# A change to a kernel

A Trainium2 kernel in Tile for eight cores. Each change is traced through the code before it is run; then its result is given, and at the end why.

## The inputs

From the reference program:

~~~python
D_MODEL = 1024
BATCH = 1
SEQ = 512
DEPTH = 2
CHUNK = 64
N_HEADS_M = 4
DH_M = 256
W_M = N_HEADS_M * DH_M
CONV_W = 4
N_HEADS_A = 8
DH_A = 128
W_A = N_HEADS_A * DH_A
N_HEADS_IDX = 8
DH_IDX = 64
IDX_W_SCALE = (N_HEADS_IDX ** -0.5) * (DH_IDX ** -0.5)
TOPK_MAX = 256
Q_BLOCK = 128
D_FF = 2816
ROPE_THETA = 10000.0
EPS = 1e-6
NEG = -1e30
FORGET_BIAS_LO = 3.0
FORGET_BIAS_HI = 6.0
SPLITS = (W_M, W_M, W_M, W_M, N_HEADS_M, N_HEADS_M, W_A, DH_A, DH_A,
          N_HEADS_IDX * DH_IDX, N_HEADS_IDX, DH_IDX, D_MODEL, D_MODEL)
N_IN = sum(SPLITS)
OFF_F = 4 * W_M + N_HEADS_M
kernel_name = 'hybrid_mlstm_dsa_sandwich_block'
_drawn_inputs = setup_float32
def setup_float32(seed: int = 0) -> dict:
    key = jax.random.key(0)
    ks = jax.random.split(key, 16)
    def nrm(k, shape, scale):
        return jax.random.normal(k, shape, jnp.float32) * scale
    def gain(k, shape):
        return 1.0 + 0.05 * jax.random.normal(k, shape, jnp.float32)
    b_in = nrm(ks[6], (DEPTH, N_IN), 0.02)
    b_in = b_in.at[:, OFF_F:OFF_F + N_HEADS_M].add(
        jnp.linspace(FORGET_BIAS_LO, FORGET_BIAS_HI, N_HEADS_M, dtype=jnp.float32))
    return {
        'x': nrm(ks[0], (BATCH, SEQ, D_MODEL), 1.0),
        'norm_mix_pre': gain(ks[1], (DEPTH, D_MODEL)),
        'norm_mix_post': gain(ks[2], (DEPTH, D_MODEL)),
        'norm_ffn_pre': gain(ks[3], (DEPTH, D_MODEL)),
        'norm_ffn_post': gain(ks[4], (DEPTH, D_MODEL)),
        'w_in': nrm(ks[5], (DEPTH, D_MODEL, N_IN), D_MODEL ** -0.5),
        'b_in': b_in,
        'conv_qk': nrm(ks[7], (DEPTH, CONV_W, 2 * W_M), CONV_W ** -0.5),
        'norm_mlstm_head': gain(ks[8], (DEPTH, W_M)),
        'norm_idx_k': gain(ks[9], (DEPTH, DH_IDX)),
        'w_branch_mlstm': nrm(ks[10], (DEPTH, W_M, D_MODEL), W_M ** -0.5),
        'w_branch_attn': nrm(ks[11], (DEPTH, W_A, D_MODEL), W_A ** -0.5),
        'w_out': nrm(ks[12], (DEPTH, D_MODEL, D_MODEL), D_MODEL ** -0.5),
        'w_ffn_gate': nrm(ks[13], (DEPTH, D_MODEL, D_FF), D_MODEL ** -0.5),
        'w_ffn_up': nrm(ks[14], (DEPTH, D_MODEL, D_FF), D_MODEL ** -0.5),
        'w_ffn_down': nrm(ks[15], (DEPTH, D_FF, D_MODEL), D_FF ** -0.5),
    }
def setup_float32(seed=0):
    import zlib
    import numpy as np
    out = dict(_drawn_inputs(seed))
    spreads = {}
    factors = {}
    for name, (base, spread) in spreads.items():
        noise = np.random.default_rng([zlib.crc32(name.encode()), seed]).standard_normal(out[name].shape)
        drawn = base * np.exp(spread * noise) if base else spread * noise
        out[name] = __import__('jax').numpy.asarray(drawn.astype(out[name].dtype))
    for name, factor in factors.items():
        out[name] = (out[name] * factor).astype(out[name].dtype)
    return out
def setup_inputs():
    return {k: jnp.asarray(v).astype(jnp.bfloat16) for k, v in setup_float32(0).items()}
~~~

## The kernel

This version passes the check below. Parts that the changes do not touch are left out, as marked.

~~~python
import contextlib
import math
import numpy as np
import ml_dtypes
import concourse.bass as bass
from concourse import mybir
from concourse.replica_groups import get_cc_xor_peer_info
BF = mybir.dt.bfloat16
F32 = mybir.dt.float32
ALU = mybir.AluOpType
ACTF = mybir.ActivationFunctionType
AX = mybir.AxisListType
G8 = [list(range(8))]
S = 512
DEPTH = 2
EPS = 1e-6
NEG = -1e30
OFF_MQ, OFF_MK, OFF_MV, OFF_MO = 0, 1024, 2048, 3072
OFF_IF = 4096
OFF_AQ = 4104
OFF_AK = 5128
OFF_GM = 5968
KVW = 840
IDX_W_SCALE = (8 ** -0.5) * (64 ** -0.5)
C8 = ("core_a", "core_b", "hbm")
CH = [q * 2 + j for j in range(2) for q in range(4)]
def input_shard_spec():
    return {
        "x": (None, C8, None),
        "w_ffn_gate": (None, None, C8),
        "w_ffn_up": (None, None, C8),
        "w_ffn_down": (None, C8, None),
    }
def _rope_table(dim):
    half = dim // 2
    inv = 10000.0 ** (-np.arange(half, dtype=np.float32) / np.float32(half))
    ang = np.arange(S, dtype=np.float32)[:, None] * inv[None, :].astype(np.float32)
    c, s = np.cos(ang).astype(np.float32), np.sin(ang).astype(np.float32)
    return np.concatenate([c, c], 1), np.concatenate([-s, s], 1)
def kernel(tc, ins, outs):
# ... lines 41 to 62 left out
    NB = bf_np.shape[1]
# ... lines 64 to 74 left out
    with (
# ... lines 76 to 78 left out
        tc.sbuf_pool(name="work", bufs=1) as tp,
        tc.psum_pool(name="ps", bufs=5) as pp,
        tc.psum_pool(name="pst", bufs=2) as pt,
        tc.psum_pool(name="psw", bufs=1) as pw,
    ):
        def psum(name, shape=(128, 512)):
            return pp.tile(list(shape), F32, name=name, tag="acc")
        def psum_t(shape, dt, name):
            return pt.tile(shape, dt, name=name, tag="tr")
        def f32w(name, shape=(128, 512)):
            return tp.tile(list(shape), F32, name=name, tag="f32w", bufs=4)
        tiles_of, dgs_of = {}, {}
        def small(name, shape, dt=F32, bufs=2):
            tiles_of[name] = t_ = tp.tile(list(shape), dt, name=name, tag=name, bufs=bufs)
            return t_
        def act_set(name):
            tc.keep_in_program_order(nc.scalar.preload_act_table_set(name))
        def warm(n, w=384):
            for _ in range(n):
                tc.keep_in_program_order(nc.tensor.matmul(idle[:, 0:w], lhsT=EYE, rhs=bc[:, 0:w], start=True, stop=True))
        EXP_SET = "exp_and_others"
        class InOrder:
            def __init__(self, eng):
                self.eng, self.last = eng, None
            def __getattr__(self, name):
                def issue(*a, **k):
                    with contextlib.ExitStack() as st:
                        if self.last is not None:
                            st.enter_context(tc.issue_after(self.last))
                        r = getattr(self.eng, name)(*a, **k)
                    self.last = r.ins
                    return r
                return issue
        pool, stream = InOrder(nc.gpsimd), InOrder(nc.sync)
        MANUAL = {mybir.EngineType.PE, mybir.EngineType.Activation, mybir.EngineType.DVE}
        LN_SET, RSQ_SET, SILU_SET = "natural_log_exp_and_others", "abs_reciprocal_sqrt_and_small", "silu_and_others"
        def exchange(dst, src, pattern, gather, stream):
            with tc.collective(replica_groups=G8, shared_outs=[dst], sems=1, stream=stream) as cc:
                (recv,) = cc.sems
                kw = dict(repeat=pattern) if gather else dict(rearrange=pattern)
                cc.remote_dma_broadcast_einops(dst, src, remote_sem=recv, **kw)
                cc.wait_inc(recv, 16, acquire=[dst])
        def pair_exchange(dst, src, stream):
            with tc.collective(replica_groups=G8, shared_outs=[dst], sems=1, stream=stream) as cc:
                (recv,) = cc.sems
                for arm in tc.SwitchCoreId([mybir.EngineType.Pool], n=128):
                    peer = get_cc_xor_peer_info(arm.logical, 1, node_id_4=arm.node_id_4)
                    cc.remote_dma(dst, src, remote_sem=recv, pid=peer.peer_pid, routing_id=peer.peer_routing_id, dma_engine_mask=peer.peer_dma_mask)
                cc.wait_inc(recv, 16, acquire=[dst])
        def load(dst, src):
            stream.dma_start(out=dst, in_=src)
        def load_cols(dst, src, step):
            for k in range(0, dst.shape[1], step):
                load(dst[:, k:k + step, :], src[:, k:k + step, :])
        x_in = tp.tile([64, 1024], BF, name="x_in", tag="f32w", bufs=4)
        load(x_in[:], ins["x"][0])
        bc = cp.tile([128, NB], BF, name="bc")
        blk = lambda i: bc[:, i * 128:(i + 1) * 128]
        EYE, ONES1024, ONES, ONES256, HEYE = (blk(i) for i in range(5))
        SEL = [blk(5), blk(6)]
        ROLL = blk(7)
        CAT, SAT = bc[:, 1024:1536], bc[:, 1536:2048]
        nc.scalar.dma_start(out=bc[:, 0:384], in_=bf_d[:, 0:384])
        idle = pw.tile([128, 512], F32, name="idle", tag="idle")
        grow = cp.tile([48, 128], BF, name="grow")
        rope = cp.tile([128, 384], F32, name="rope")
        CI, SI, CA, SA = rope[:, 0:64], rope[:, 64:128], rope[:, 128:256], rope[:, 256:384]
        nik_all = cp.tile([64, DEPTH, 64], BF, name="nik_all")
# ... lines 147 to 150 left out
        brow = cp.tile([1, DEPTH, KVW + 8], BF, name="brow")
        nc.scalar.dma_start(out=grow[0:16, :], in_=ins["norm_mix_pre"][:, :].rearrange("l (c p) -> (l c) p", p=128))
        fc = cp.tile([128, 576], F32, name="fc")
        gpost = cp.tile([128, DEPTH, 256], BF, name="gpost")
        TOKQ = fc[:, 448:576]
        EYEF, SELQ, TRIM, SWAP = fc[:, 0:128], fc[:, 128:192], fc[:, 192:320], fc[:, 320:448]
        NORMS = ("norm_mix_pre", "norm_ffn_pre", "norm_ffn_post")
        def indexer_weights(l):
            wl = ins["w_in"][l].rearrange("(k p) c -> p k c", p=128)
            w_kv = wp.tile([128, 8, KVW + 8], BF, name="w_kv")
            load_cols(w_kv[:, :, 256:KVW], wl[:, :, OFF_AK + 256:OFF_AK + KVW], 1)
            load(w_kv[:, :, KVW:KVW + 8], wl[:, :, OFF_IF:OFF_IF + 8])
            return w_kv
        w_kv0 = indexer_weights(0)
        load(brow[:, :, 0:KVW], ins["b_in"][:, OFF_AK:OFF_AK + KVW].unsqueeze(0))
        load(brow[:, :, KVW:KVW + 8], ins["b_in"][:, OFF_IF:OFF_IF + 8].unsqueeze(0))
        ones_row = bc[0:1, 256:384]
        sel = cp.tile([4, 129], F32, name="sel")
        adm = cp.tile([128, 256], F32, name="adm")
        selb = cp.tile([4, 128], BF, name="selb")
        kcs = cp.tile([64, DEPTH, 128], F32, name="kcs")
        NP = 30
        prow = cp.tile([32, 128], BF, name="prow")
        pcol = cp.tile([128, NP], F32, name="pcol")
        gcol = cp.tile([128, 48], F32, name="gcol")
        PR = {}
        epsc = cp.tile([128, 1], F32, name="epsc")
        nc.vector.memset(epsc[:], EPS)
        l16 = cp.tile([128, 1], F32, name="l16")
        nc.vector.memset(l16[:], math.log(16.0))
        leps = cp.tile([128, 1], F32, name="leps")
        nc.vector.memset(leps[:], math.log(EPS / 2))
        ones4 = cp.tile([4, 1], F32, name="ones4")
        nc.vector.memset(ones4[:], 1.0)
        def key_tables(l_, eng):
            n_ = nik_all[:, l_, :]
            eng.tensor_tensor(out=kcs[:, l_, 0:64], in0=CI[0:64], in1=n_, op=ALU.mult)
            eng.tensor_tensor(out=kcs[:, l_, 64:96], in0=SI[0:64, 0:32], in1=n_[:, 32:64], op=ALU.mult)
            eng.tensor_tensor(out=kcs[:, l_, 96:128], in0=SI[0:64, 32:64], in1=n_[:, 0:32], op=ALU.mult)
        pid = nc.sync.partition_id()
        def more_constants():
            load(fc[:, 0:192], f32_d[:, 0:192])
            load(rope[0:64, 128:384], rope_d[bass.ds(pid * 64, 64), 128:384])
# ... lines 194 to 225 left out
        def param_cols():
            ppr = psum_t([128, NP], BF, "ppr")
            nc.tensor.transpose(ppr[:], prow[0:NP, :], EYE[0:NP, 0:NP])
            nc.scalar.copy(out=pcol[:], in_=ppr[:])
        nmh = cp.tile([128, DEPTH], BF, name="nmh")
        gcol0 = cp.tile([128, 16], F32, name="gcol0")
        def gain_cols(dst, n, copy=nc.vector.tensor_copy):
            pg_ = psum_t([128, n], BF, "pgc")
            nc.tensor.transpose(pg_[:], grow[0:n, :], EYE[0:n, 0:n])
            copy(out=dst[:].rearrange("p (n j q) -> p n j q", j=2, q=4), in_=pg_[:].rearrange("p (n q j) -> p n j q", j=2, q=4))
        def gain(i, l):
            r = i * 16 + l * 8
            src = gcol0 if i == 0 else gcol
            return src[:, r:r + 8].unsqueeze(2).broadcast_to([128, 8, 32])
        def col(*key):
            return pcol[:, PR[key]:PR[key] + 1]
        xT = [ap.tile([128, 8, 32], F32, name=f"xT{hf}") for hf in range(2)]
        px = psum_t([128, 8, 64], BF, "px")
        for kk in range(8):
            nc.tensor.transpose(px[:, kk, :], x_in[:, CH[kk] * 128:(CH[kk] + 1) * 128], EYE[0:64, 0:64])
        for hf in range(2):
# ... lines 247 to 249 left out
        def square(src, hf):
            sq = small(f"sq{hf}", [128, 8, 32], BF, 1)
            nc.scalar.activation(out=sq[:], in_=src, func=ACTF.Square)
            return sq
        def inv_rms(sq, hf):
            pr = psum_t([128, 32], F32, "pr")
            for kk in range(8):
                nc.tensor.matmul(pr[:], lhsT=ONES1024, rhs=sq[:, kk, :], start=kk == 0, stop=kk == 7)
            rs = small(f"rs{hf}", [128, 32], F32, 1)
            nc.scalar.activation(out=rs[:], in_=pr[:], func=ACTF.Abs_reciprocal_sqrt, bias=epsc[:])
            return rs[:].unsqueeze(1).broadcast_to([128, 8, 32])
        def norm_in(zT, hf, g_post):
            sq = square(zT, hf)
            zg = small(f"zg{hf}", [128, 8, 32], F32, 1)
            nc.vector.tensor_tensor(out=zg[:], in0=zT, in1=g_post, op=ALU.mult)
            return zg, sq
        def norm_add(zg, sq, hf, dst):
            rs = inv_rms(sq, hf)
            nc.vector.tensor_tensor(out=zg[:], in0=zg[:], in1=rs, op=ALU.mult)
            nc.vector.tensor_tensor(out=dst, in0=xT[hf][:], in1=zg[:], op=ALU.add)
        def rope_apply(dst, src, Ct, St, n, d, P0, P1, name, eng=nc.vector):
            h = d // 2
            a = tp.tile([128, n, d], F32, name=f"ra{name}", tag=f"ra{n}_{d}")
            b = tp.tile([128, n, d], F32, name=f"rb{name}", tag=f"rb{n}_{d}")
            P = P1 - P0
            cb = Ct[P0:P1].unsqueeze(1).broadcast_to([P, n, d])
            eng.tensor_tensor(out=a[P0:P1], in0=src, in1=cb, op=ALU.mult)
            s1 = St[P0:P1, 0:h].unsqueeze(1).broadcast_to([P, n, h])
            s2 = St[P0:P1, h:d].unsqueeze(1).broadcast_to([P, n, h])
            eng.tensor_tensor(out=b[P0:P1, :, 0:h], in0=src[:, :, h:d], in1=s1, op=ALU.mult)
            eng.tensor_tensor(out=b[P0:P1, :, h:d], in0=src[:, :, 0:h], in1=s2, op=ALU.mult)
            eng.tensor_tensor(out=dst, in0=a[P0:P1], in1=b[P0:P1], op=ALU.add)
        hT = ap.tile([128, 8, 64], BF, name="hT")
        hTlo = ap.tile([128, 8, 64], BF, name="hTlo")
        def layer_pre(l, hf, h_all, zT_fn=None, g_post=None):
            hp_ = ap.tile([128, 8, 32], BF, name=f"hp{hf}")
# ... lines 286 to 306 left out
        def gathered(name):
            return ap.tile([128, 2, 8, 8, 32], BF, name=name, tag="h_all")
        act_set(RSQ_SET)
        h_all = gathered("h_all0")
        pre = [layer_pre(0, hf, h_all) for hf in range(2)]
        for hf in (0, 1, 0, 1):
            next(pre[hf], None)
        for l in range(DEPTH):
# ... lines 315 to 320 left out
            w_m = wp.tile([128, 8, 512], BF, name="w_m", tag="w_m")
            def load_m(i, o):
                load_cols(w_m[:, :, i * 128:(i + 1) * 128], wl[:, :, bass.ds(o + pid * 128, 128)], 2)
# ... lines 324 to 326 left out
            w_ag = wp.tile([128, 8, 384], BF, name="w_ag", tag="w_ag")
            w_aq, w_g = w_ag[:, :, 0:128], w_ag[:, :, 128:384]
            w_bm, w_ba, w_o = (wp.tile([128, 8, 1024], BF, name=n_) for n_ in ("w_bm", "w_ba", "w_o"))
            def load_square(w_, src):
                for k in range(8):
                    for c in range(2):
                        load(w_[:, k, c * 512:(c + 1) * 512], src[l, k * 128:(k + 1) * 128, c * 512:(c + 1) * 512])
            def load_early():
                load_m(1, OFF_MK)
                load_cols(w_aq, wl[:, :, bass.ds(OFF_AQ + pid * 128, 128)], 2)
            def load_late():
                if l == 0:
                    late_constants(1)
                load_m(2, OFF_MV)
                if l == 0:
                    late_constants(2)
                load_m(3, OFF_MO)
                for i in range(2):
                    load_cols(w_g[:, :, i * 128:(i + 1) * 128], wl[:, :, bass.ds(OFF_GM + i * 1024 + pid * 128, 128)], 2)
            def load_squares():
                load_square(w_ba, ins["w_branch_attn"])
                load_square(w_bm, ins["w_branch_mlstm"])
            def load_ffn():
                w_f2 = wp.tile([128, 8, 704], BF, name="w_f2", tag="w_m")
                w_fg, w_fu = w_f2[:, :, 0:352], w_f2[:, :, 352:704]
                load_cols(w_fg, ins["w_ffn_gate"][l].rearrange("(k p) c -> p k c", p=128), 1)
                load_cols(w_fu, ins["w_ffn_up"][l].rearrange("(k p) c -> p k c", p=128), 1)
                w_fd = wp.tile([128, 3, 1024], BF, name="w_fd", tag="w_ag")
                for kt in range(3):
                    r = 128 if kt < 2 else 96
                    for c in range(2):
                        load(w_fd[:r, kt, c * 512:(c + 1) * 512], ins["w_ffn_down"][l, kt * 128:kt * 128 + r, c * 512:(c + 1) * 512])
                return w_f2, w_fd
            if l > 0:
                load_squares()
                load_m(0, OFF_MQ)
                load_early()
            def own_mm(dst, w, c0, c1, n, idx=False):
                srcs = [hT] + ([hTlo] if (hp and idx) else [])
                for si, src in enumerate(srcs):
                    for kk in range(8):
                        for g, c in enumerate((c0, c1)):
                            nc.tensor.matmul(dst[g * 64:(g + 1) * 64], lhsT=src[:, kk, :], rhs=w[:, CH[kk], c:c + n], start=si == 0 and kk == 0, stop=False)
                for g, c in enumerate((c0, c1)):
                    nc.tensor.matmul(dst[g * 64:(g + 1) * 64], lhsT=ones_row[:, 0:64], rhs=brow[0:1, l, c:c + n], start=False, stop=True)
            def proj(name, w, c0, ps_=None, k0=0, k1=8):
                ps_ = ps_ or psum(name)
                for kk in range(k0, k1):
                    nc.tensor.matmul(ps_[:], lhsT=w[:, CH[kk], c0:c0 + 128], rhs=h_all[:, :, :, kk, :], start=kk == 0, stop=kk == 7)
                return ps_[:].rearrange("p (h r t) -> p h r t", h=2, t=32)
            def nat(t_):
                return t_.rearrange("p (r h t) -> p h r t", h=2, t=32)
            qkT = ap.tile([128, 2, 2, 512], BF, name="qkT", tag="qkT")
            pres = {}
            def conv_weights(l_, i):
                dg = small(f"dg{i}", [128, 4, 128], BF, 1)
                for j in range(4):
                    c_ = col(("cq", "ck")[i], l_, j)
                    if l_ == 0:
                        nc.scalar.activation(out=dg[:, j, :], in_=EYE, func=ACTF.Copy, scale=c_)
                    else:
                        pool.tensor_scalar_mul(out=dg[:, j, :], in0=EYE, scalar1=c_)
                dgs_of[l_, i] = dg
            def qk_evac(i, pq):
                pre = small("pre", [128, 516], BF)
                nc.gpsimd.memset(pre[:, 0:4], 0.0)
                nc.scalar.activation(out=nat(pre[:, 4:516]), in_=pq, func=ACTF.Identity, bias=col(("mq", "mk")[i], l, 0))
                pres[i] = pre
            def qk_conv(i):
                dg, pre = dgs_of[l, i], pres[i]
                pc = psum("pc")
                for j in range(4):
                    nc.tensor.matmul(pc[:], lhsT=dg[:, j, :], rhs=pre[:, 1 + j:513 + j], start=j == 0, stop=j == 3)
                nc.scalar.activation(out=qkT[:, 0, i, :], in_=pc[:], func=ACTF.Silu)
# ... lines 401 to 427 left out
            ki4 = tp.tile([64, 4, 64], BF, name="ki4")
# ... lines 429 to 440 left out
            NK = 2 if hp else 1
# ... lines 442 to 444 left out
            kip = tp.tile([128, 2, 64], BF, name="kip")
            nc.scalar.copy(out=kip[:, 0:NK], in_=ptk[:, 0:NK])
            kv_all = ap.tile([128, 4, 8, 64], BF, name="kv_all", tag="kv_all")
# ... lines 448 to 459 left out
            if hp:
                qir = tp.tile([128, 4, 64], F32, name="qir", tag="qir")
                rope_apply(qir[:], piq[:, 0:256].rearrange("p (n d) -> p n d", n=4), CI, SI, 4, 64, 0, 128, "qi")
                qi2 = tp.tile([128, 4, 2, 64], BF, name="qi2")
                nc.vector.tensor_copy(out=qi2[:, :, 0, :], in_=qir[:])
                nc.vector.tensor_tensor(out=qi2[:, :, 1, :], in0=qir[:], in1=qi2[:, :, 0, :], op=ALU.subtract)
            else:
                qi2 = tp.tile([128, 2, 2, 64], BF, name="qi2")
# ... lines 468 to 471 left out
            wsel = tp.tile([128, 4, 64], F32 if hp else BF, name="wsel")
# ... lines 473 to 479 left out
            if_all = ap.tile([4, 2, 8, 64], F32, name="if_all", tag="if_all")
            exchange(if_all[:], ifp[:], "R p j t -> S p j R t", True, "if")
            NQ = qi2.shape[1]
            qiT = tp.tile([128, 4, 128], BF, name="qiT")
            pqi = psum_t([128, 4, 128], BF, "pqi")
            for j in range(NQ):
                nc.tensor.transpose(pqi[:, j, :], qi2[:, j, :, :], EYE)
            nc.scalar.copy(out=qiT[:, 0:NQ], in_=pqi[:, 0:NQ])
            bo2 = small("bo2", [128, 5])
            def half_biases():
                pool.tensor_scalar_mul(out=bo2[:, 4:5], in0=col("aq", l, 0), scalar1=128 ** -0.5)
                pool.tensor_scalar_mul(out=bo2[:, 0:1], in0=col("mo", l, 0), scalar1=0.5)
                pool.tensor_scalar_mul(out=bo2[:, 2:3], in0=col("gm", l, 0), scalar1=0.5)
                pool.tensor_scalar_mul(out=bo2[:, 3:4], in0=col("ga", l, 0), scalar1=0.5)
            if l > 0:
                half_biases()
            def key_value():
                pkv = psum("pkv")
                own_mm(pkv[:, 0:128], w_kv, 0, 128, 128)
                return pkv
            def key_rope(pkv):
                kf = tp.tile([64, 128], F32, name="kf", tag="qir")
                nc.scalar.copy(out=kf[:], in_=pkv[0:64, 0:128])
                kv_tok = tp.tile([128, 128], BF, name="kv_tok")
                nc.scalar.copy(out=kv_tok[64:128, :], in_=pkv[64:128, 0:128])
                rope_apply(kv_tok[0:64, :].unsqueeze(1), kf[:].unsqueeze(1), CA, SA, 1, 128, 0, 64, "k", pool)
                return kv_tok
            if l > 0:
                kv_tok = key_value()
            if l == 0:
                kv_tok = key_rope(key_value())
            rowA = ap.tile([4, 2, 512], F32, name="rowA", tag="zp0")
            rowM = ap.tile([4, 512], F32, name="rowM", tag="em")
            rowC = ap.tile([4, 2, 512], BF, name="rowC")
            ir = if_all[:, 0, :, :].rearrange("p r t -> p (r t)")
            fr = if_all[:, 1, :, :].rearrange("p r t -> p (r t)")
            nc.vector.tensor_tensor_scan(out=rowA[:, 0, :], data0=ones4[:, 0:1].broadcast_to([4, 512]), data1=fr, initial=0.0, op0=ALU.mult, op1=ALU.add)
            nc.vector.tensor_tensor_scan(out=rowM[:], data0=fr, data1=ir, initial=0.0, op0=ALU.add, op1=ALU.max)
            def decay_rows():
                pool.tensor_tensor(out=rowC[:, 0, :], in0=rowM[:], in1=rowA[:, 0, :], op=ALU.subtract)
                pool.tensor_tensor(out=rowA[:, 1, :], in0=ir, in1=rowA[:, 0, :], op=ALU.subtract)
            def floor_rows():
                pool.tensor_tensor(out=rowM[:], in0=rowA[:, 0, :], in1=rowC[:, 0, :], op=ALU.add)
            kiA = ki_all[:, 0, :, :].rearrange("p r t -> p (r t)")
            kiB = ki_all[:, 1, :, :].rearrange("p r t -> p (r t)")
            psS = psum("psS")
            rls = []
            def head_sum(j):
                for kh in range(2):
                    nc.tensor.matmul(psS[kh * 64:(kh + 1) * 64, 0:256], lhsT=wsel[:, j, :], rhs=rls[j][:, kh * 256:(kh + 1) * 256], start=j == 0, stop=j == 3)
            for j in range(4):
                psc = psum("psc")
                if hp:
                    nc.tensor.matmul(psc[:], lhsT=qiT[:, j, :], rhs=kiA, start=True, stop=False)
                    nc.tensor.matmul(psc[:], lhsT=qiT[:, j, :], rhs=kiB, start=False, stop=True)
                else:
                    rr = slice((j % 2) * 64, (j % 2) * 64 + 64)
                    nc.tensor.matmul(psc[:], lhsT=qiT[rr, j // 2, :], rhs=kiA[rr], start=True, stop=True)
                rl = f32w("rl") if hp else tp.tile([128, 512], BF, name="rl", tag="f32w", bufs=4)
                nc.scalar.activation(out=rl[:], in_=psc[:], func=ACTF.Relu)
                rls.append(rl)
                if hp and j >= 2:
                    head_sum(j - 2)
            if hp:
                head_sum(2)
                head_sum(3)
            else:
                pkv = key_value()
                head_sum(0)
                head_sum(1)
                head_sum(2)
                head_sum(3)
                kv_tok = key_rope(pkv)
            act_set(SILU_SET)
            sc = ap.tile([128, 256], F32, name="sc")
            nc.vector.tensor_tensor(out=sc[:], in0=psS[:, 0:256], in1=adm[:], op=ALU.add)
            wk = ap.tile([128, 256], F32, name="wk")
            top = ap.tile([128, 128], F32, name="top")
# ... lines 558 to 563 left out
            if l == 0:
                param_cols()
                half_biases()
                pool.tensor_copy(out=selb[:], in_=sel[:, 0:128])
                conv_weights(0, 0)
            pq0 = proj("pq", w_m, 0)
            qk_evac(0, pq0)
            if l == 0:
                conv_weights(0, 1)
            decay_rows()
            pq1 = proj("pq", w_m, 128)
            qk_evac(1, pq1)
            kvp = tp.tile([128, 2, 64], BF, name="kvp")
            ptv = psum_t([128, 2, 64], BF, "ptv")
            nc.tensor.transpose(ptv[:], kv_tok[:], EYE)
            nc.scalar.copy(out=kvp[:], in_=ptv[:])
            exchange(kv_all[:, 0:2], kvp[:], "R p j t -> S p j R t", True, "kv")
            kT = kv_all[:, 0, :, :].rearrange("p r t -> p (r t)")
            pM = psum("pM")
            nc.tensor.matmul(pM[:], lhsT=selb[:], rhs=rowC[:, 0, :], start=True, stop=True)
            qk_conv(0)
            Mb = ap.tile([128, 512], F32, name="Mb", tag="Mb")
            nc.scalar.activation(out=Mb[:], in_=pM[:], func=ACTF.Identity, bias=l16[:])
            Md = ap.tile([128, 4, 128], F32, name="Md", tag="Md")
# ... lines 588 to 590 left out
            act_set(EXP_SET)
            paq = proj("paq", w_aq, 0)
            aqb = tp.tile([128, 512], BF, name="aqb", tag="aqb")
            nc.scalar.activation(out=nat(aqb[:]), in_=paq, func=ACTF.Identity, scale=128 ** -0.5, bias=bo2[:, 4:5])
            pa = psum_t([128, 4], F32, "pa")
            for t in range(4):
                nc.tensor.matmul(pa[:, t:t + 1], lhsT=rowA[:, 1, t * 128:(t + 1) * 128], rhs=sel[:, 128:129], start=True, stop=True)
            acol = small("acol", [128, 4])
            nc.scalar.copy(out=acol[:], in_=pa[:])
            prl = psum("prl")
            nc.tensor.matmul(prl[:], lhsT=ROLL, rhs=aqb[:], start=True, stop=True)
            aq1 = tp.tile([128, 512], BF, name="aq1", tag="aq1")
            pool.tensor_tensor(out=aq1[:], in0=aqb[:], in1=CAT, op=ALU.mult)
            aq2 = tp.tile([128, 512], BF, name="aq2")
            nc.scalar.copy(out=aq2[:], in_=prl[:])
            pool.tensor_tensor(out=aq2[:], in0=aq2[:], in1=SAT, op=ALU.mult)
            qa = ap.tile([128, 8, 64], BF, name="qa")
            pool.tensor_tensor(out=qa[:].rearrange("p s t -> p (s t)"), in0=aq1[:], in1=aq2[:], op=ALU.add)
            q_all = ap.tile([128, 8, 64], BF, name="q_all")
# ... lines 610 to 613 left out
            def ml_decay(st):
                W = 512 - st * 128
                dw = f32w("dw")
                nc.scalar.activation(out=dw[:, 0:128], in_=Md[:, st, :], func=ACTF.Exp, scale=-1.0, bias=acol[:, st:st + 1])
                if W > 128:
                    nc.scalar.activation(out=dw[:, 128:W], in_=Mb[:, st * 128 + 128:512], func=ACTF.Exp, scale=-1.0, bias=acol[:, st:st + 1])
                dws[st] = dw
            def ml_score(st):
                W = 512 - st * 128
                pS = psum("pS")
                for d in range(2):
                    nc.tensor.matmul(pS[:, 0:W], lhsT=qkT[:, d, 1, st * 128:(st + 1) * 128], rhs=qkT[:, d, 0, st * 128:512], start=d == 0, stop=d == 1)
                sb = small("sb", [128, 512], BF)
                nc.scalar.copy(out=sb[:, 0:W], in_=pS[:, 0:W])
                sT = small("sT", [128, 512], BF, 4)
                pool.tensor_tensor(out=sT[:, 0:W], in0=sb[:, 0:W], in1=dws[st][:, 0:W], op=ALU.mult)
                sTs[st] = sT
            acc = {}
            def ml_sum(st):
                W = 512 - st * 128
                if st == 0:
                    acc["n"], acc["d"] = psum("pn"), psum("pd")
                sT = sTs[st]
                nc.tensor.matmul(acc["n"][:, st * 128:512], lhsT=vt[:, st, :], rhs=sT[:, 0:W], start=st == 0, stop=st == 3)
                nc.tensor.matmul(acc["d"][:, st * 128:512], lhsT=ONES, rhs=sT[:, 0:W], start=st == 0, stop=st == 3)
            vA = ap.tile([128, 4, 128], BF, name="vA")
            def attn_v():
                pva = psum_t([128, 4, 128], BF, "pva")
                for j in range(4):
                    nc.tensor.transpose(pva[:, j, :], kv_all[:, 1, 2 * j:2 * j + 2, :], EYE)
                return pva
            def den_floor():
                pem = psum("pem")
                nc.tensor.matmul(pem[:], lhsT=selb[:], rhs=rowC[:, 1, :], start=True, stop=True)
                return pem
            gps = {}
            def gate_mm(i, w_, c0, k0, k1):
                if k0 == 0:
                    gps[i] = psum("pg")
                for kk in range(k0, k1):
                    nc.tensor.matmul(gps[i][:], lhsT=w_[:, CH[kk], c0:c0 + 128], rhs=h_all[:, :, :, kk, :], start=kk == 0, stop=kk == 7)
            def gate_src(i):
                return gps[i][:].rearrange("p (h r t) -> p h r t", h=2, t=32)
            ml_decay(0)
            ml_decay(1)
            gate_mm("o", w_m, 384, 0, 4)
            vf = tp.tile([128, 512], BF, name="vf", tag="vf")
            nc.scalar.activation(out=nat(vf[:]), in_=pvf, func=ACTF.Identity, bias=col("mv", l, 0))
            ml_decay(2)
            ml_decay(3)
            pvt = psum_t([128, 4, 128], BF, "pvt")
            for t in range(4):
                nc.tensor.transpose(pvt[:, t, :], vf[:, t * 128:(t + 1) * 128], EYE)
            vt = ap.tile([128, 4, 128], BF, name="vt")
            nc.scalar.copy(out=vt[:], in_=pvt[:])
            ml_score(0)
            psw = psum_t([128, 128], F32, "psw")
            nc.tensor.matmul(psw[:], lhsT=SWAP, rhs=top[:], start=True, stop=True)
            mm2 = tp.tile([128, 128], F32, name="mm2")
            nc.vector.scalar_tensor_tensor(out=mm2[:], in0=psw[:], scalar=-1e29, in1=top[:, ::-1], op0=ALU.max, op1=ALU.max)
            thr = small("thr", [128, 1])
            nc.vector.tensor_reduce(out=thr[:], in_=mm2[:], axis=AX.X, op=ALU.min)
            mb = ap.tile([128, 256], BF, name="mb")
            nc.vector.tensor_scalar(out=mb[:], in0=sc[:], scalar1=thr[:], scalar2=NEG, op0=ALU.is_lt, op1=ALU.mult)
            for st in range(1, 4):
                ml_score(st)
            pva = attn_v()
            nc.vector.tensor_copy(out=vA[:], in_=pva[:])
            nc.scalar.activation(out=rowC[:, 1, :], in_=rowM[:], func=ACTF.Exp, scale=-2.0, bias=leps[0:4])
            PT = [ap.tile([128, 4, 2, 128], BF, name=f"PT{a}") for a in range(2)]
            haT = [ap.tile([128, 4, 64], BF, name=f"haT{a}") for a in range(2)]
            pls, pes = {}, {}
            def attn_logits(g):
                pl = psum("pl")
                for kh in range(2):
                    c = slice(kh * 256, (kh + 1) * 256)
                    nc.tensor.matmul(pl[:, c], lhsT=q_all[:, 2 * g:2 * g + 2, :], rhs=kT[:, c], start=True, stop=False)
                    nc.tensor.matmul(pl[:, c], lhsT=SEL[kh], rhs=mb[:], start=False, stop=True)
                pls[g] = pl
            def attn_exp(g):
                pl = pls[g]
                nb = small("nb", [128, 1], F32, 4)
                nc.vector.tensor_reduce(out=nb[:], in_=pl[:], axis=AX.X, op=ALU.max, negate=True)
                pe = small("pe", [128, 512], BF, 4)
                sm = small("sm", [128, 1], F32, 4)
                nc.scalar.activation(out=pe[:], in_=pl[:], func=ACTF.Exp, bias=nb[:], accum_out=sm[:])
                pes[g] = (pe, sm)
            def attn_scale(g):
                pe, sm = pes[g]
                ri = small("ri", [128, 1])
                nc.vector.reciprocal(out=ri[:], in_=sm[:])
                nc.vector.tensor_scalar_mul(out=pe[:], in0=pe[:], scalar1=ri[:])
            def attn_transpose(g):
                t_ = psum_t([128, 4, 128], BF, "PTp")
                for s_ in range(4):
                    nc.tensor.transpose(t_[:, s_, :], pes[g][0][:, s_ * 128:(s_ + 1) * 128], EYE)
                nc.vector.tensor_copy(out=PT[g // 2][:, :, g % 2, :], in_=t_[:])
            def attn_pv(a):
                pho = psum("pho")
                for st in range(4):
                    nc.tensor.matmul(pho[:, 0:256], lhsT=vA[:, st, :], rhs=PT[a][:, st, :, :], start=st == 0, stop=st == 3)
                nc.vector.tensor_copy(out=haT[a][:].rearrange("p k t -> p (k t)"), in_=pho[:, 0:256])
            gp = ap.tile([128, 8, 2, 64], BF, name="gp")
            def gate_act(i):
                gth = f32w("gth")
                nc.scalar.activation(out=nat(gth[:]), in_=gate_src(i), func=ACTF.Tanh, scale=0.5, bias=bo2[:, 2 + i:3 + i])
                pool.tensor_scalar(out=gp[:, :, i, :], in0=gth[:].rearrange("p (s t) -> p s t", s=8), scalar1=0.5, scalar2=0.5, op0=ALU.mult, op1=ALU.add)
            pool.tensor_scalar_mul(out=bo2[:, 1:2], in0=nmh[:, l:l + 1], scalar1=0.5)
            for g in range(4):
                attn_logits(g)
            gate_mm("o", w_m, 384, 4, 8)
            attn_exp(0)
            attn_exp(1)
            attn_exp(2)
            attn_scale(0)
            attn_exp(3)
            og = ap.tile([128, 512], F32, name="og")
            nc.scalar.activation(out=nat(og[:]), in_=gate_src("o"), func=ACTF.Tanh, scale=0.5, bias=bo2[:, 0:1])
            pool.tensor_scalar(out=og[:], in0=og[:], scalar1=1.0, scalar2=bo2[:, 1:2], op0=ALU.add, op1=ALU.mult)
            for st in range(4):
                ml_sum(st)
            pn, pd = acc["n"], acc["d"]
            attn_scale(1)
            attn_transpose(0)
            un = tp.tile([128, 512], BF, name="un", tag="vf")
            nc.scalar.copy(out=un[:], in_=pn[:])
            usp = ap.tile([128, 8, 2, 64], BF, name="usp", tag="aq2")
            pool.tensor_tensor(out=usp[:, :, 0, :], in0=og[:].rearrange("p (r t) -> p r t", t=64), in1=un[:].rearrange("p (r t) -> p r t", t=64), op=ALU.mult)
            p2 = f32w("p2")
            nc.scalar.activation(out=p2[:], in_=pd[:], func=ACTF.Square, scale=math.sqrt(EPS / 2))
            attn_scale(2)
            attn_transpose(1)
            pem = den_floor()
            d2 = tp.tile([128, 512], BF, name="d2", tag="aqb")
            nc.vector.tensor_tensor(out=d2[:], in0=p2[:], in1=pem[:], op=ALU.max)
            sqn = tp.tile([128, 512], BF, name="sqn", tag="aq1")
            nc.scalar.activation(out=sqn[:], in_=pn[:], func=ACTF.Square)
            gate_mm(0, w_g, 0, 0, 4)
            attn_scale(3)
            attn_transpose(2)
            attn_transpose(3)
            pq2 = psum("pq2")
            nc.tensor.matmul(pq2[:], lhsT=ONES256, rhs=sqn[:], start=True, stop=False)
            nc.tensor.matmul(pq2[:], lhsT=EYE, rhs=d2[:], start=False, stop=True)
            nc.scalar.copy(out=usp[:, :, 1, :], in_=pq2[:].rearrange("p (r t) -> p r t", t=64))
            us_all = ap.tile([128, 8, 2, 64], BF, name="us_all")
            exchange(us_all[:], usp[:], "R p S e t -> S p R e t", False, "u")
            gate_mm(0, w_g, 0, 4, 8)
            gate_act(0)
            gate_mm(1, w_g, 128, 0, 8)
            gate_act(1)
            attn_pv(0)
            attn_pv(1)
            g_all = ap.tile([128, 8, 2, 64], BF, name="g_all")
            exchange(g_all[:], gp[:], "R p S g t -> S p R g t", False, "g")
            act_set(RSQ_SET)
            if l == 0:
                key_tables(1, pool)
                gain_cols(gcol, 48, nc.scalar.copy)
            def quarter_mm(pb, w_, src, k0=0, k1=8):
                for k in range(k0, k1):
                    lhs, row = src(k)
                    for q in range(4):
                        nc.tensor.matmul(pb[q * 32:(q + 1) * 32, 0:256], lhsT=lhs, rhs=w_[:, row, q * 256:(q + 1) * 256], start=k == 0, stop=k == 7, tile_position=(0, q * 32))
                return pb
            gv = g_all[:].rearrange("p (q j) g t -> p g j q t", j=2)
            yT = [ap.tile([128, 8, 32], BF, name=f"yT{hf}") for hf in range(2)]
            pbs = {}
            def branch_mm(hf, bi, k0=0, k1=8):
                ts = slice(hf * 32, (hf + 1) * 32)
                if k0 == 0:
                    pbs[hf, bi] = psum("pb")
                if bi == 0:
                    quarter_mm(pbs[hf, bi], w_bm, lambda k: (um[hf][:, k // 2, k % 2, :], k), k0, k1)
                else:
                    quarter_mm(pbs[hf, bi], w_ba, lambda k: (haT[k // 4][:, k % 4, ts], k), k0, k1)
# ... lines 790 to 806 left out
            def mixer_out(hf):
# ... lines 808 to 831 left out
                fp = ap.tile([128, 8, 32], BF, name=f"fp{hf}")
# ... lines 833 to 837 left out
            tot = tp.tile([128, 4, 64], F32, name="tot")
            nc.vector.tensor_tensor(out=tot[:], in0=sv[:, :, 0, :], in1=sv[:, :, 1, :], op=ALU.add)
            nc.scalar.activation(out=tot[:], in_=tot[:], func=ACTF.Abs_reciprocal_sqrt)
            um = [ap.tile([128, 4, 2, 32], BF, name=f"um{hf}") for hf in range(2)]
# ... lines 842 to 864 left out
            gT = [ap.tile([128, 3, 256], BF, name=f"gT{hf}", tag=("Mb", "Md")[hf]) for hf in range(2)]
            def ffn_up(hf):
                def up_mm(ps, c0, m, p0, t0, tn):
                    for kk in range(8):
                        nc.tensor.matmul(ps[p0:p0 + m, 0:tn], lhsT=w_f2[:, CH[kk], c0:c0 + m], rhs=f_all[:, hf, t0 // 32:(t0 + tn) // 32, kk, :], start=kk == 0, stop=kk == 7, tile_position=(0, p0))
                def glu(ps_g, ps_u, pg, pu, m, po, ft, t0, tn):
                    sg = f32w("sg", (128, 256))
                    nc.scalar.activation(out=sg[po:po + m, 0:tn], in_=ps_g[pg:pg + m, 0:tn], func=ACTF.Silu)
                    nc.vector.tensor_tensor(out=gT[hf][po:po + m, ft, t0:t0 + tn], in0=sg[po:po + m, 0:tn], in1=ps_u[pu:pu + m, 0:tn], op=ALU.mult)
# ... lines 874 to 890 left out
            z_alls = [ap.tile([128, 8, 8, 32], BF, name=f"z_all{hf}", tag=("qkT" if hf == 0 else "kv_all")) for hf in range(2)]
            def ffn_down(hf):
                zp = ap.tile([128, 8, 8, 32], BF, name=f"zp{hf}", tag=f"zp{hf}")
# ... lines 894 to 913 left out
            def ffn_zT(hf):
                warm(2 + hf)
                pz2 = psum("pz2")
                for r in range(8):
                    nc.tensor.matmul(pz2[:, 0:256], lhsT=HEYE, rhs=z_alls[hf][:, r, :, :], start=r == 0, stop=r == 7)
                return pz2[:, 0:256].rearrange("p (k t) -> p k t", t=32)
# ... lines 920 to 933 left out
            else:
# ... lines 935 to 938 left out
                for hf in range(2):
                    zg, sq = zsq[hf]
                    xb = tp.tile([128, 8, 32], BF, name=f"xb{hf}", tag=f"xg{hf}")
# ... lines 942 to 949 left out
                    x_all = ap.tile([128, 8, 256], BF, name=f"x_all{hf}", tag=f"zp{hf}")
# ... lines 951 to 956 left out
~~~

## The check

Each version is built for the chip and then run in the instruction-level simulator with its race detector on. The run must end, and the outputs must be finite and agree with the reference within bounds. A version can fail by a data race, a semaphore race, a deadlock, NaN or inf, wrong values, a read of memory that it has not written, or a refusal by the build. The simulator fills memory that was never written with NaN and refuses most reads of bytes that still belong to an earlier tile. Tile gives a tile its slot at its first write; tiles of one tag take their slots in the order in which the code first writes them, while other ready work may be reordered; a deadlock over slots is found when the kernel is built.

## Change 1, to the kernel above

~~~diff
--- before.py
+++ after.py
@@ -168,6 +168,8 @@
         sel = cp.tile([4, 129], F32, name="sel")
         adm = cp.tile([128, 256], F32, name="adm")
         selb = cp.tile([4, 128], BF, name="selb")
+        selc = cp.tile([36, 1], BF, name="selc")
+        rowB = cp.tile([36, 512], BF, name="rowB")
         kcs = cp.tile([64, DEPTH, 128], F32, name="kcs")
         NP = 30
         prow = cp.tile([32, 128], BF, name="prow")
@@ -374,6 +376,11 @@
                 for kk in range(k0, k1):
                     nc.tensor.matmul(ps_[:], lhsT=w[:, CH[kk], c0:c0 + 128], rhs=h_all[:, :, :, kk, :], start=kk == 0, stop=kk == 7)
                 return ps_[:].rearrange("p (h r t) -> p h r t", h=2, t=32)
+            def proj_part(ps_, w, c0, hf, k0=0, k1=8):
+                for kk in range(k0, k1):
+                    nc.tensor.matmul(ps_[:, hf * 256:(hf + 1) * 256], lhsT=w[:, CH[kk], c0:c0 + 128], rhs=h_all[:, hf, :, kk, :], start=kk == 0, stop=kk == 7)
+            def tokens(ps_):
+                return ps_[:].rearrange("p (h r t) -> p h r t", h=2, t=32)
             def nat(t_):
                 return t_.rearrange("p (r h t) -> p h r t", h=2, t=32)
             qkT = ap.tile([128, 2, 2, 512], BF, name="qkT", tag="qkT")
@@ -481,10 +488,15 @@
             exchange(if_all[:], ifp[:], "R p j t -> S p j R t", True, "if")
             NQ = qi2.shape[1]
             qiT = tp.tile([128, 4, 128], BF, name="qiT")
+            if l > 0:
+                pqs = [psum("pq") for _ in range(2)]
+                proj_part(pqs[0], w_m, 0, 0)
             pqi = psum_t([128, 4, 128], BF, "pqi")
             for j in range(NQ):
                 nc.tensor.transpose(pqi[:, j, :], qi2[:, j, :, :], EYE)
             nc.scalar.copy(out=qiT[:, 0:NQ], in_=pqi[:, 0:NQ])
+            if l > 0:
+                proj_part(pqs[1], w_m, 128, 0, 0, 4)
             bo2 = small("bo2", [128, 5])
             def half_biases():
                 pool.tensor_scalar_mul(out=bo2[:, 4:5], in0=col("aq", l, 0), scalar1=128 ** -0.5)
@@ -504,8 +516,6 @@
                 nc.scalar.copy(out=kv_tok[64:128, :], in_=pkv[64:128, 0:128])
                 rope_apply(kv_tok[0:64, :].unsqueeze(1), kf[:].unsqueeze(1), CA, SA, 1, 128, 0, 64, "k", pool)
                 return kv_tok
-            if l > 0:
-                kv_tok = key_value()
             if l == 0:
                 kv_tok = key_rope(key_value())
             rowA = ap.tile([4, 2, 512], F32, name="rowA", tag="zp0")
@@ -518,6 +528,8 @@
             def decay_rows():
                 pool.tensor_tensor(out=rowC[:, 0, :], in0=rowM[:], in1=rowA[:, 0, :], op=ALU.subtract)
                 pool.tensor_tensor(out=rowA[:, 1, :], in0=ir, in1=rowA[:, 0, :], op=ALU.subtract)
+                pool.tensor_copy(out=rowB[0:4, :], in_=rowA[:, 1, :])
+                pool.tensor_tensor(out=rowB[32:36, :], in0=rowA[:, 1, :], in1=rowB[0:4, :], op=ALU.subtract)
             def floor_rows():
                 pool.tensor_tensor(out=rowM[:], in0=rowA[:, 0, :], in1=rowC[:, 0, :], op=ALU.add)
             kiA = ki_all[:, 0, :, :].rearrange("p r t -> p (r t)")
@@ -547,7 +559,9 @@
                 pkv = key_value()
                 head_sum(0)
                 head_sum(1)
+                proj_part(pqs[1], w_m, 128, 0, 4, 6)
                 head_sum(2)
+                proj_part(pqs[1], w_m, 128, 0, 6, 8)
                 head_sum(3)
                 kv_tok = key_rope(pkv)
             act_set(SILU_SET)
@@ -565,13 +579,24 @@
                 param_cols()
                 half_biases()
                 pool.tensor_copy(out=selb[:], in_=sel[:, 0:128])
+                pool.memset(selc[:], 0.0)
+                pool.memset(rowB[:], 0.0)
+                for p in (0, 32):
+                    pool.tensor_copy(out=selc[p:p + 4, :], in_=sel[:, 128:129])
                 conv_weights(0, 0)
-            pq0 = proj("pq", w_m, 0)
+                pq0 = proj("pq", w_m, 0)
+            else:
+                proj_part(pqs[0], w_m, 0, 1)
+                pq0 = tokens(pqs[0])
             qk_evac(0, pq0)
             if l == 0:
                 conv_weights(0, 1)
             decay_rows()
-            pq1 = proj("pq", w_m, 128)
+            if l == 0:
+                pq1 = proj("pq", w_m, 128)
+            else:
+                proj_part(pqs[1], w_m, 128, 1)
+                pq1 = tokens(pqs[1])
             qk_evac(1, pq1)
             kvp = tp.tile([128, 2, 64], BF, name="kvp")
             ptv = psum_t([128, 2, 64], BF, "ptv")
@@ -594,7 +619,7 @@
             nc.scalar.activation(out=nat(aqb[:]), in_=paq, func=ACTF.Identity, scale=128 ** -0.5, bias=bo2[:, 4:5])
             pa = psum_t([128, 4], F32, "pa")
             for t in range(4):
-                nc.tensor.matmul(pa[:, t:t + 1], lhsT=rowA[:, 1, t * 128:(t + 1) * 128], rhs=sel[:, 128:129], start=True, stop=True)
+                nc.tensor.matmul(pa[:, t:t + 1], lhsT=rowB[:, t * 128:(t + 1) * 128], rhs=selc[:], start=True, stop=True)
             acol = small("acol", [128, 4])
             nc.scalar.copy(out=acol[:], in_=pa[:])
             prl = psum("prl")
@@ -654,9 +679,19 @@
                     nc.tensor.matmul(gps[i][:], lhsT=w_[:, CH[kk], c0:c0 + 128], rhs=h_all[:, :, :, kk, :], start=kk == 0, stop=kk == 7)
             def gate_src(i):
                 return gps[i][:].rearrange("p (h r t) -> p h r t", h=2, t=32)
+            gp = ap.tile([128, 8, 2, 64], BF, name="gp")
+            def gate_act(i):
+                gth = f32w("gth")
+                nc.scalar.activation(out=nat(gth[:]), in_=gate_src(i), func=ACTF.Tanh, scale=0.5, bias=bo2[:, 2 + i:3 + i])
+                pool.tensor_scalar(out=gp[:, :, i, :], in0=gth[:].rearrange("p (s t) -> p s t", s=8), scalar1=0.5, scalar2=0.5, op0=ALU.mult, op1=ALU.add)
+            og = ap.tile([128, 512], F32, name="og")
+            def output_gate():
+                nc.scalar.activation(out=nat(og[:]), in_=gate_src("o"), func=ACTF.Tanh, scale=0.5, bias=bo2[:, 0:1])
+                pool.tensor_scalar(out=og[:], in0=og[:], scalar1=1.0, scalar2=bo2[:, 1:2], op0=ALU.add, op1=ALU.mult)
+            pool.tensor_scalar_mul(out=bo2[:, 1:2], in0=nmh[:, l:l + 1], scalar1=0.5)
             ml_decay(0)
             ml_decay(1)
-            gate_mm("o", w_m, 384, 0, 4)
+            gate_mm("o", w_m, 384, 0, 8)
             vf = tp.tile([128, 512], BF, name="vf", tag="vf")
             nc.scalar.activation(out=nat(vf[:]), in_=pvf, func=ACTF.Identity, bias=col("mv", l, 0))
             ml_decay(2)
@@ -665,7 +700,12 @@
             for t in range(4):
                 nc.tensor.transpose(pvt[:, t, :], vf[:, t * 128:(t + 1) * 128], EYE)
             vt = ap.tile([128, 4, 128], BF, name="vt")
+            if l > 0:
+                output_gate()
             nc.scalar.copy(out=vt[:], in_=pvt[:])
+            if l > 0:
+                gate_mm(0, w_g, 0, 0, 8)
+                gate_act(0)
             ml_score(0)
             psw = psum_t([128, 128], F32, "psw")
             nc.tensor.matmul(psw[:], lhsT=SWAP, rhs=top[:], start=True, stop=True)
@@ -713,23 +753,15 @@
                 for st in range(4):
                     nc.tensor.matmul(pho[:, 0:256], lhsT=vA[:, st, :], rhs=PT[a][:, st, :, :], start=st == 0, stop=st == 3)
                 nc.vector.tensor_copy(out=haT[a][:].rearrange("p k t -> p (k t)"), in_=pho[:, 0:256])
-            gp = ap.tile([128, 8, 2, 64], BF, name="gp")
-            def gate_act(i):
-                gth = f32w("gth")
-                nc.scalar.activation(out=nat(gth[:]), in_=gate_src(i), func=ACTF.Tanh, scale=0.5, bias=bo2[:, 2 + i:3 + i])
-                pool.tensor_scalar(out=gp[:, :, i, :], in0=gth[:].rearrange("p (s t) -> p s t", s=8), scalar1=0.5, scalar2=0.5, op0=ALU.mult, op1=ALU.add)
-            pool.tensor_scalar_mul(out=bo2[:, 1:2], in0=nmh[:, l:l + 1], scalar1=0.5)
             for g in range(4):
                 attn_logits(g)
-            gate_mm("o", w_m, 384, 4, 8)
             attn_exp(0)
             attn_exp(1)
             attn_exp(2)
             attn_scale(0)
             attn_exp(3)
-            og = ap.tile([128, 512], F32, name="og")
-            nc.scalar.activation(out=nat(og[:]), in_=gate_src("o"), func=ACTF.Tanh, scale=0.5, bias=bo2[:, 0:1])
-            pool.tensor_scalar(out=og[:], in0=og[:], scalar1=1.0, scalar2=bo2[:, 1:2], op0=ALU.add, op1=ALU.mult)
+            if l == 0:
+                output_gate()
             for st in range(4):
                 ml_sum(st)
             pn, pd = acc["n"], acc["d"]
@@ -748,7 +780,10 @@
             nc.vector.tensor_tensor(out=d2[:], in0=p2[:], in1=pem[:], op=ALU.max)
             sqn = tp.tile([128, 512], BF, name="sqn", tag="aq1")
             nc.scalar.activation(out=sqn[:], in_=pn[:], func=ACTF.Square)
-            gate_mm(0, w_g, 0, 0, 4)
+            if l == 0:
+                gate_mm(0, w_g, 0, 0, 4)
+            else:
+                gate_mm(1, w_g, 128, 0, 4)
             attn_scale(3)
             attn_transpose(2)
             attn_transpose(3)
@@ -758,9 +793,12 @@
             nc.scalar.copy(out=usp[:, :, 1, :], in_=pq2[:].rearrange("p (r t) -> p r t", t=64))
             us_all = ap.tile([128, 8, 2, 64], BF, name="us_all")
             exchange(us_all[:], usp[:], "R p S e t -> S p R e t", False, "u")
-            gate_mm(0, w_g, 0, 4, 8)
-            gate_act(0)
-            gate_mm(1, w_g, 128, 0, 8)
+            if l == 0:
+                gate_mm(0, w_g, 0, 4, 8)
+                gate_act(0)
+                gate_mm(1, w_g, 128, 0, 8)
+            else:
+                gate_mm(1, w_g, 128, 4, 8)
             gate_act(1)
             attn_pv(0)
             attn_pv(1)
~~~

### Trace

1. Hunks in order.
 - Constants: new `selc` [36,1] BF and `rowB` [36,512] BF in `cp`.
 - Helpers `proj_part`, `tokens`: half-bank projections.
 - For l > 0: two `pq` tiles (tag `acc`, 5 bufs) are taken early. `proj_part(pqs[0], w_m, 0, 0)` runs before the `pqi` transposes, and k 0..3 of hf 0 of `pqs[1]` after them.
 - The early `kv_tok = key_value()` for l > 0 is removed.
 - `decay_rows`: two more Pool operations write `rowB[0:4]` and `rowB[32:36]`.
 - The non-`hp` branch: k 4..6 and 6..8 of `pqs[1]` between head sums.
 - l == 0: memsets and copies fill `selc` and `rowB`; `pq0`, `pq1` split by layer.
 - `pa` matmuls read `rowB` and `selc`.
 - `gp`, `gate_act`, `og`, `output_gate` and the `bo2[:, 1:2]` write move earlier; `gate_mm("o", ..., 0, 8)` is whole.
 - l > 0: `output_gate()` before the `vt` copy, then `gate_mm(0, w_g, 0, 0, 8)` and `gate_act(0)` before `ml_score(0)` (tag `f32w`, 4 bufs).
 - Later pieces of the gates are dropped or split by layer.

2. Space. `rowB` takes 512 x 2 = 1024 bytes per partition and `selc` a few bytes. The growth is about 1 KiB and the total cannot be formed from the printed lines.

3. Half-bank accumulation: can the second half's `start` damage the first? In `pqs[0]`, hf 0 runs kk 0..7 into columns 0:256, with start at kk 0 and stop at kk 7. Later hf 1 starts on columns 256:512 of the same bank. By the Trainium skill's page on PSUM, `first_mm` clears bits across the 2 KiB bank but leaves the data. Columns 0:256 receive no further add, so they stay intact. In `pqs[1]`, hf 0 receives k 0..3, 4..5, 6..7, all ahead of the hf 1 start at kk 0. The interleaved `psS` sums use another tile's bank. The sums are right.

4. Slots of tag `acc` in layer 1, in first-write order: pqs0, pqs1, psc0, psc1, psc2, psc3, pkv, psS. The first five fill the slots. psc3 needs psc0, freed by its Relu. pkv takes psc1's slot and psS takes psc2's, each freed by a Relu already issued. Nothing there waits on `pqs`. The pair is freed by `qk_evac(0, pq0)` and `qk_evac(1, pq1)`, and pkv by `key_rope`. This stretch builds, as far as the printed lines go (558 to 563 are left out).

5. `pqs` and `kv_tok` names. `pqs` exists only for l > 0 and is read in the non-`hp` branch. The assignment of `hp` is not printed. The old code stored a raw `key_value()` for l > 0 and called `key_rope` only at l == 0 or in the non-`hp` branch, while `kv_tok[:]` is then transposed as a bf16 tile. That fits `hp` only at l == 0. In layer 1 `kv_tok = key_rope(pkv)` supplies the tile.

6. `rowB` and `selc` contents. At l == 0 `pool.memset(rowB[:], 0.0)` precedes `decay_rows()`, both through `pool`. Rows 4..31 stay 0 and rows 0..3 and 32..35 are written per layer. `selc` has the selector column at 0:4 and 32:36 and 0 elsewhere. The product is sel times (hi + lo), a two-term bf16 split of the fp32 row. K is 36, both operands BF, starting at partition 0. Two-input Pool operands both start at partition 0, with the output at 32. Values are close to the old fp32 ones.

7. `bo2[:, 1:2]` is written by Pool before either `output_gate()`. In layer 0 its reader comes after the exponentials; in layer 1 before the `vt` copy. `bo2[:, 0:1]` and `bo2[:, 2:3]` come from `half_biases()`, issued earlier in both layers. These reads have their writers.

8. Tag `f32w` in layer 1: how many slots are live when `gth` is first written? `f32w` gives `tag="f32w", bufs=4`. The order is:
 - `ml_decay(0)`: dw0, first slot.
 - `ml_decay(1)`: dw1, second.
 - `ml_decay(2)`: dw2, third.
 - `ml_decay(3)`: dw3, fourth. All four are needed until their scores.
 - `output_gate()` writes `og`, an `ap` tile, so no `f32w` slot.
 - `gate_act(0)`: `gth = f32w("gth")`, a fifth tile, first written by the Tanh.
 The slot for `gth` must come from one of dw0..dw3. The earlier `rl` tiles are read by head sums and are already finished with; they also cannot add slots, since there are four in all.

9. What frees dw0? Its only reader is in `ml_score(0)`: `pool.tensor_tensor(out=sT[:, 0:W], in0=sb[:, 0:W], in1=dws[st][:, 0:W], op=ALU.mult)`. dw1, dw2 and dw3 are read only by the same line for st 1, 2 and 3. In layer 1 `gate_act(0)` stands before `ml_score(0)`.

10. Could the scheduler move the score ahead of the gate? The gate's second line is `pool.tensor_scalar(out=gp[:, :, i, :], in0=gth[:]...)`. Both it and the score product go through `pool = InOrder(nc.gpsimd)`, whose `issue` enters `tc.issue_after(self.last)`. So the product is ordered after the `gp` operation through the chain. The cycle is: Tanh into `gth` needs a slot of dw0..dw3; that slot needs a score product; the product must follow the `gp` operation; the `gp` operation reads `gth`, written by that Tanh. No member can go first. The cycle holds even when ScalarE work is free to move. If ScalarE also keeps code order, `nc.scalar.copy(out=sb...)` sits behind the Tanh too, closing a second loop.

11. Does layer 0 meet the same loop? There `gate_act(0)` stays after the `us_all` exchange. By then all four products are issued, so dw0..dw3 are released for `p2` and `gth`. Layer 0 is free of it. DEPTH is 2, so layer 1 is always built.

12. Remaining places. For `acc` in layer 1, pg("o") is freed by `output_gate` before pg(0), which `gate_act(0)` would free before pS. Four `pl` tiles follow with pS freed by its copies. `gate_mm(1, w_g, 128, 0, 4)` then 4..8 forms one complete group. These add no other fault.

13. Weighing. Values, bank bits and initialisation of the new buffers hold up. The fifth `f32w` tile in layer 1 is certain on every schedule to wait on a product ordered after its own reader. The build's slot allocation is forecast to stop on this as a deadlock before any simulation.

Verdict before the run: it deadlocks (chance of passing: 3 in 100).

### Result

The version deadlocked.

~~~text
concourse.bass_interp.DeadlockException: Deadlock detected!
Tile f_all_2636 (needed by I-2940, InstRemoteDMABroadcastHostgenTriggerAnt from kernel.py::116) is waiting for a slot of tag 'h_all' of pool 'act' (bufs=1); all of that tag's slots are held by h_all1_1741.
Tile gth_2447 (needed by I-2448, InstActivation from kernel.py::685) is waiting for a slot of tag 'f32w' of pool 'work' (bufs=4); all of that tag's slots are held by dw_2407, dw_2410, dw_2424, dw_2427.
Tile w_fd_2969 (needed by I-2970, InstDMACopy from kernel.py::108) is waiting for a slot of tag 'w_ag' of pool 'w' (bufs=1); all of that tag's slots are held by w_ag_1866.
Tile pl_2497 (needed by I-2498, InstMatmult from kernel.py::730) is waiting for a slot of tag 'acc' of pool 'ps' (bufs=5); all of that tag's slots are held by pS_2450, pS_2465, pS_2472, pS_2479, pg_2438.
If the tiles on a line above must be live at the same time, raise bufs= for their tag or give some of them another tag.
Core 0, ins I-2449, InstTensorScalarPtr from kernel.py::108 deadlocked waiting for instruction I-2448, InstActivation from kernel.py::685 to complete in instruction I-2449
Core 0, ins I-2454, InstTensorCopy from kernel.py::652 deadlocked waiting for instruction I-2448, InstActivation from kernel.py::685 to start in instruction I-2454
Core 0, ins I-2456, InstTensorTensor from kernel.py::108 deadlocked waiting for instruction I-2454, InstTensorCopy from kernel.py::652 to complete in instruction I-2456
Core 0, ins I-2456, InstTensorTensor from kernel.py::108 deadlocked waiting for instruction I-2449, InstTensorScalarPtr from kernel.py::108 to start in instruction I-2456
Core 0, ins I-2469, InstTensorCopy from kernel.py::652 deadlocked waiting for instruction I-2454, InstTensorCopy from kernel.py::652 to start in instruction I-2469
Core 0, ins I-2471, InstTensorTensor from kernel.py::108 deadlocked waiting for instruction I-2469, InstTensorCopy from kernel.py::652 to complete in instruction I-2471
[cut]
~~~

## Trying a fix

Steps 8 to 10 of the trace found this fault: gth_2447 (I-2448, line 685) waits for dw_2407, dw_2410, dw_2424 or dw_2427, while product I-2456 waits for the start of I-2449, which reads gth, and for copy I-2454, itself queued behind I-2448. Only gate_act(0) must move, behind ml_score(0).

~~~diff
--- before.py
+++ after.py
@@ -706,6 +706,7 @@
             if l > 0:
                 gate_mm(0, w_g, 0, 0, 8)
+            ml_score(0)
+            if l > 0:
                 gate_act(0)
-            ml_score(0)
             psw = psum_t([128, 128], F32, "psw")
             nc.tensor.matmul(psw[:], lhsT=SWAP, rhs=top[:], start=True, stop=True)
~~~

The product of ml_score(0) now precedes the gp operation in the Pool chain and frees dw0 for gth; p2 and the second gth come after all four products. No byte is added. In acc, pg(0) now lives beside pS of score 0, two of five slots, and its Tanh frees it before the four pl tiles. What remains is what the deadlock hid: the half-bank sums, the bf16 split and the Pool writes at partition 32, none yet simulated. Chance of passing: 85 in 100.

The patched version passed the check.

The run confirms that placing `gate_act(0)` after `ml_score(0)` breaks the loop, and the half-bank sums and the `rowB` split pass with it, though no run tested those hunks alone; the patched version was not run on a chip. It cures the fault, and the Tanh no longer precedes the first score. "Only gate_act(0) must move" is too strong, since a separate tag for `gth` would also break the loop, given room in SBUF for its slot; that was not run.

## Why change 1 failed

The rule that decides is that a tile of a full tag waits for the last reader of a live tile, and that reader must not be ordered behind the waiting write. The limit comes from `bufs=4` in `f32w`, the order from `tc.issue_after(self.last)` in `InOrder`. Before the change `gate_act(0)` stood after all four score products, so every `dw` could be released first.

On a chip. The build stops while the instructions are being ordered, so no program exists and nothing reaches a chip.

The trace in hindsight. The cause was reached by the right route, and steps 8 to 10 decided it. The result settles step 10's open condition, "If ScalarE also keeps code order": the message shows the second loop as well. Step 11 fits: the stuck `gth_2447` comes ahead of a score copy, while `dw` tiles hold all four slots, and the code has that order only for `l > 0`. Step 5 inferred the value of `hp` from how the printed lines use it, since its assignment is not printed, and step 4 noted left-out lines. The deadlocked build could not test steps 3, 6 and 7; the patched version keeps the lines they describe and passes.

To carry over. When work that takes a tile of a shared tag is moved ahead of the readers of that tag's live tiles, count the live tiles against `bufs=`. Then check whether those readers are ordered, on any engine, behind the moved work.
